# A change to a kernel

A Trainium2 kernel in raw Bass. Each change is traced through the code before it is run; then its result is given, and at the end why.

## The inputs

From the reference program:

~~~python
D_MODEL = 1024
BATCH = 1
SEQ = 256
DEPTH = 2
DEC_BATCH = 1
DEC_SEQ = 64
PAST_LEN = 128
CHUNK = 64
Q_BLOCK = 128
HEAD_DIM = 64
MIX_WIDTH = D_MODEL
H_MEM = 4
MEM_WIDTH = H_MEM * HEAD_DIM
SELF_WIDTH = MIX_WIDTH - MEM_WIDTH
H_A = SELF_WIDTH // (2 * HEAD_DIM)
H_B = SELF_WIDTH // HEAD_DIM
N_MEM = 256
N_BUCKETS = 32
REL_MAX_DIST = 128
D_FF = ((8 * D_MODEL // 3 + 127) // 128) * 128
N_A = DEPTH // 2
N_B = DEPTH - N_A
EPS = 1e-6
NEG_INF = -1e30
SCALE = HEAD_DIM ** -0.5
kernel_name = 'yoco_diff_fox_streaming_step'
~~~

The reference program's inputs, by name, type and shape:

~~~text
x_prompt: float32 [1, 256, 1024]
x_sample: float32 [1, 64, 1024]
mem_prompt: float32 [1, 256, 1024]
cache_a_k: float32 [1, 1, 128, 6, 2, 64]
cache_a_v: float32 [1, 1, 128, 6, 128]
cache_b_k: float32 [1, 128, 12, 64]
cache_b_v: float32 [1, 128, 12, 64]
cache_b_logf: float32 [1, 128, 12]
cache_mem_k: float32 [2, 1, 256, 4, 64]
cache_mem_v: float32 [2, 1, 256, 4, 64]
rel_table: float32 [32, 6]
g_ffn1: float32 [2, 1024]
w_ffn1_in: float32 [2, 1024, 5632]
w_ffn1_out: float32 [2, 2816, 1024]
g_attn: float32 [2, 1024]
g_ffn2: float32 [2, 1024]
w_ffn2_in: float32 [2, 1024, 5632]
w_ffn2_out: float32 [2, 2816, 1024]
w_out: float32 [2, 1024, 1024]
g_mem: float32 [2, 1024]
w_mkv: float32 [2, 1024, 512]
g_qm: float32 [2, 64]
g_km: float32 [2, 64]
w_in_a: float32 [1, 1024, 2560]
g_qa: float32 [1, 64]
g_ka: float32 [1, 64]
lam_q1: float32 [1, 64]
lam_k1: float32 [1, 64]
lam_q2: float32 [1, 64]
lam_k2: float32 [1, 64]
g_sub: float32 [1, 128]
w_in_b: float32 [1, 1024, 1024]
g_qb: float32 [1, 64]
g_kv: float32 [1024]
w_kv: float32 [1024, 1548]
b_f: float32 [12]
g_kb: float32 [64]
~~~

## The kernel

This version passes the check below. Parts that the changes do not touch are left out, as marked.

~~~python
import math
from contextlib import ExitStack
import concourse.bass as bass
import numpy as np
from concourse import mybir
F32 = mybir.dt.float32
F32R = mybir.dt.float32r
ALU = mybir.AluOpType
ACT = mybir.ActivationFunctionType
AX = mybir.AxisListType
P = 128
D = 1024
# ... lines 13 to 16 left out
R = ROWS_P + ROWS_S
HD = 64
H_A, H_B, H_MEM = 6, 12, 4
N_BUCKETS = 32
EPS = 1e-6
SCALE = HD ** -0.5
NEG = -1e30
LAM_INIT = 0.8 - 0.6 * math.exp(-0.3 * 0)
BLK = KD * 256
BLK_OUT = (KF // 2) * P
NREL = ROWS_P + P - 1
GAIN = {n: KD * i for i, n in enumerate(
    ["mem0", "mem1", "ffn1_0", "attn_0", "ffn2_0", "kv", "ffn1_1", "attn_1", "ffn2_1"])}
HGAIN = {n: 9 * KD + i for i, n in enumerate(
    ["qa", "ka", "qm0", "qm1", "km0", "km1", "qb", "kb", "sub"])}
NGAIN = 9 * KD + 9
STAGES = [("in0", 11, 44, KD), ("mkv0", 1, 4, KD), ("mkv1", 1, 4, KD), ("out0", 8, 8, 0), ("pa", 5, 20, KD), ("wo0", 2, 8, 0),
          ("in1", 11, 44, KD), ("out1", 8, 8, 0), ("kv", 3, 12, KD),
          ("in2", 11, 44, KD), ("out2", 8, 8, 0), ("pb", 2, 8, KD), ("wo1", 2, 8, 0),
          ("in3", 11, 44, KD), ("out3", 8, 8, 0)]
PAIR0, TILE0, XN0 = {}, {}, {}
_n = _t = _x = 0
for _name, _pairs, _tiles, _xs in STAGES:
    PAIR0[_name], TILE0[_name], XN0[_name] = _n, _t, _x
    _n, _t, _x = _n + _pairs, _t + _tiles, _x + _xs
NEXT = {a[0]: b[0] for a, b in zip(STAGES, STAGES[1:])}
KIND = {"mkv": BLK, "in": BLK, "out": BLK_OUT, "pa": BLK, "pb": BLK, "wo": BLK, "kv": BLK}
def block_size(stage):
    return KIND[stage.rstrip("0123456789")]
NORM = {"in0": 0, "mkv0": 1, "pa": 2, "in1": 3, "kv": 4, "pb": 5, "in3": 6}
HNORM = {"mkv0": (0, 2, 0), "mkv1": (1, 2, 2), "pa_k": (2, 6, 4), "pa_q": (3, 6, 10), "pa_m": (4, 2, 16),
         "sub": (5, 6, 18), "kv": (6, 6, 24), "pb_m": (7, 2, 30), "pb_q": (8, 6, 32)}
IN_MS = ("pa_q", "pb_m")
HEAD_FREE = {"mkv0": 0, "mkv1": 1, "pa_k": 2, "pa_q": 2, "pa_m": 3, "sub": 5, "kv": 6, "pb_m": 7, "pb_q": 7}
AUX0 = {"mkv0": 0}
AUX0["mkv1"] = AUX0["mkv0"] + 2 + 2
AUX0["pa_k"] = AUX0["mkv1"] + 2 + 2
AUX0["pa_q"] = AUX0["pa_k"] + 6
AUX0["pa_v"] = AUX0["pa_q"] + 4
AUX0["pa_q4"] = AUX0["pa_v"] + 5
AUX0["pa_m"] = AUX0["pa_q4"] + 2
AUX0["kv"] = AUX0["pa_m"] + 2
AUX0["dec"] = AUX0["kv"] + 1 + 6 + 1 + 6
AUX0["pb_m"] = AUX0["dec"] + 2
WF = KD * HD + HD
def offsets(sizes):
    at, table = 0, {}
    for name, n in sizes:
        table[name] = (at, n)
        at += n
    return table, at
EARLY_AT, EARLY = offsets([("gain", NGAIN), ("ones_d", 1), ("eps", 1), ("ident", P)])
SELECT_AT, SELECT = offsets([("selq", 14 + P), ("selo", 15 + P), ("spread", 8 * P)])
LATE_AT, LATE = offsets([("causal", 256), ("zero", 1), ("bf", H_B), ("clf", H_B)])
CHUNKED = [(0, 0, 0, 0, 64), (1, 0, 64, 128, 128), (2, 0, 192, 256, 192), (3, 1, 0, 512, 256), (4, 1, 256, 768, 192)]
SQUARE = [(0, 0, 0, 0, 128), (1, 0, 128, 128, 256), (0, 1, 0, 384, 128), (1, 1, 128, 512, 256), (2, 1, 384, 768, 192)]
SHARE = 96
def attention_units(layer):
    heads, memory = [], []
    for t in range(6):
        if layer == 0:
            heads.append(dict(kind="diff", tile=t, q=[t] * 5, segs=SQUARE,
                              turn=[(0, 0, 0), (128, 0, 128), (256, 0, 256), (768, 1, 384), (896, 1, 448)]))
            continue
        heads.append(dict(kind="fox", tile=t, q=[t] * 5, segs=CHUNKED,
                          turn=[(0, 0, 0), (128, 0, 128), (256, 0, 256), (384, 1, 0),
                                (512, 0, 384), (640, 1, 128), (768, 1, 256), (896, 1, 384)],
                          turned=(512, 512)))
    memory.append(dict(kind="mem_s", tile=6, q=[6, 7], segs=[(4, 0, 0, 0, 256), (4, 1, 0, 512, 256)],
                       turn=[(0, 0, 0), (128, 1, 0), (512, 0, 128), (640, 1, 128)], turned=(256, 256)))
    for t in (6, 7):
        memory.append(dict(kind="mem", tile=t, q=[t] * 4,
                           segs=[(c, c // 2, 256 * (c % 2), 256 * c, 256) for c in range(4)],
                           turn=[(0, 0, 0), (128, 1, 0), (256, 0, 128), (384, 1, 128),
                                 (512, 0, 256), (640, 1, 256), (768, 0, 384), (896, 1, 384)],
                           turned=(512, 512)))
    return memory + heads if layer else heads + memory
START = [(0, 1), (1, 2), (2, 4), (4, 6), (6, 8)]
LAST = len(START) - 1
HALF_AT = {3: 0, 4: 1}
ROW_BANK = [4, 5, 2, 3, 4, 5]
STORED = {"in1": 16 * 6, "in2": 16 * 7}
UNITS = [attention_units(0), attention_units(1)]
NU = len(UNITS[0])
EW = 1024
DEC = 832
DEC_HI = 640
def encoder_kernel(nc, a):
    ctx = ExitStack()
    with ctx:
        def sb(name, shape, dt=F32, where=ctx):
            return where.enter_context(nc.sbuf_tensor(name, shape, dt))
        def sem(name):
            return ctx.enter_context(nc.semaphore(name))
        raw = [sb(f"raw{s}", [P, BLK]) for s in range(2)]
        whi = [sb(f"whi{s}", [P, BLK], F32R) for s in range(2)]
        wlo = [sb(f"wlo{s}", [P, BLK], F32R) for s in range(2)]
        x = sb("x", [P, KD, R])
        with ExitStack() as region:
            ew12 = sb("ew12", [P, 2, EW], F32, region)
            sb("between", [P, EW], F32, region)
        xhi = sb("xhi", [P, KD, R], F32R)
        xlo = sb("xlo", [P, KD, R], F32R)
        with ExitStack() as region:
            hhi = sb("hhi", [P, KF, R], F32R, region)
            hlo = sb("hlo", [P, KF, R], F32R, region)
        with ExitStack() as region:
            wfs = sb("wfs", [P, WF], F32R, region)
        with ExitStack() as region:
            sb("below", [P, 14 * R], F32, region)
            dec = sb("dec", [P, DEC], F32R, region)
        qk = sb("qk", [P, 14, R])
        vT = sb("vT", [P, 6, R])
        mixhi = sb("mixhi", [P, KD, R], F32R)
        mixlo = sb("mixlo", [P, KD, R], F32R)
        with ExitStack() as region:
            sb("beneath", [P, 8 * R], F32, region)
            memt = sb("memt", [P, KD, N_MEM], F32, region)
        sb("under", [P, 8 * R])
        bias_s = sb("bias_s", [P, H_A, 192])
        dgq = sb("dgq", [P, 2, 4, P])
        minus = sb("minus", [P, P])
        sb("above", [P, 8 * R - H_A * 192 - 9 * P])
        rt0, rt1, rt2 = sb("rt0", [P, R]), sb("rt1", [P, R]), sb("rt2", [P, R])
        with ExitStack() as region:
            turns = sb("turns", [P, DEC + DEC_HI], F32R, region)
        with ExitStack() as region:
            gate = sb("gate", [P, 2, R], F32, region)
            silu = sb("silu", [P, 2, R], F32, region)
            up = sb("up", [P, 2, R], F32, region)
            hid = sb("hid", [P, 2, R], F32, region)
            lz = sb("lz", [P, 3, H_B], F32, region)
            lt = sb("lt", [P, 6, 3, H_B], F32, region)
            sq = sb("sq", [P, 2, R], F32, region)
            wf = sb("wf", [P, WF], F32, region)
        pt = sb("pt", [P, 2, EW])
        ew0 = sb("ew0", [P, EW])
        dg = sb("dg", [P, 2, HD])
        sb("beyond", [P, 2, 4, HD])
        idd = sb("idd", [P, HD])
# ... lines 157 to 189 left out
        gsub = sb("gsub", [P, 1])
        lam = sb("lam", [P, 4])
        nb = sb("nb", [P, 2, 5])
        sm = sb("sm", [P, 2, 5])
        rc = sb("rc", [P, 2, 5])
        lf = sb("lf", [P, 3, H_B])
        lf8 = sb("lf8", [P, 4, H_B])
        lf8_hi = sb("lf8_hi", [P, 3 * H_B + P], F32R)
        lf8_lo = sb("lf8_lo", [P, 3 * H_B + P], F32R)
        zT = qk[0:H_B, 13, :]
        scratch = nc.dram_tensor("bias_scratch", [64, H_A, NREL + 1], F32, kind="Internal").ap()
        pairs = [ctx.enter_context(nc.psum_tensor(f"pair{i}", [P, 1024], F32)) for i in range(2)]
        banks = [pairs[i // 2][:, 512 * (i % 2):512 * (i % 2) + 512] for i in range(4)]
        banks += [ctx.enter_context(nc.psum_tensor(f"bank{i}", [P, 512], F32)) for i in (4, 5)]
        aux = [banks[4], banks[5]]
        OB = ctx.enter_context(nc.psum_tensor("outs", [P, 1024], F32))
        MS, HS = OB[:, 0:512], OB[:, 512:1024]
        def part(array, offsets, name):
            o, n = offsets[name]
            return array[:, o:o + n]
        ident, gain, ones_d, epsc = (part(early, EARLY_AT, n) for n in ("ident", "gain", "ones_d", "eps"))
        selq, selo, spread = (part(select, SELECT_AT, n) for n in ("selq", "selo", "spread"))
        causal, zero, bfb, clf = (part(late, LATE_AT, n) for n in ("causal", "zero", "bf", "clf"))
        def out_tile_of(t):
            return qk[:, t if t < 6 else t + 6, :]
        def tile_a(j):
            return qk[:, 6 + j, :] if j < 6 else qk[:, j - 6, :] if j < 12 else vT[:, j - 12, :] if j < 18 else qk[:, j - 6, :]
        def tile_b(j):
            return qk[:, 6 + j, :] if j < 2 else qk[:, j - 2, :]
        def pair_of(column):
            return spread[:, column * P:(column + 1) * P]
        landed = [sem(f"landed{s}") for s in range(2)]
        hi_ready = [sem(f"hi_ready{s}") for s in range(2)]
        lo_ready = [sem(f"lo_ready{s}") for s in range(2)]
        half_used = sem("half_used")
        acc_ready = sem("acc_ready")
        acc_free = sem("acc_free")
        xn_hi = sem("xn_hi")
        xn_lo = sem("xn_lo")
        sq_ready = sem("sq_ready")
        ssum_step = sem("ssum_step")
        ms_ready = sem("ms_ready")
        root = sem("root")
        r_ready = sem("r_ready")
        hsq_ready = sem("hsq_ready")
        hsq_raw = sem("hsq_raw")
        hlo_ready = sem("hlo_ready")
        hstat = sem("hstat")
        hr_ready = sem("hr_ready")
        aux_ready = sem("aux_ready")
        aux_free = sem("aux_free")
        silu_out = sem("silu_out")
        hid_ready = sem("hid_ready")
        hh_ready = sem("hh_ready")
        hl_ready = sem("hl_ready")
        s_ready = sem("s_ready")
        s_taken = sem("s_taken")
        exp_done = sem("exp_done")
        rc_ready = sem("rc_ready")
        w_ready = sem("w_ready")
        w_first = sem("w_first")
# ... lines 251 to 256 stand in the diff
        o_taken = sem("o_taken")
        mix_hi = sem("mix_hi")
        mix_lo = sem("mix_lo")
        sub_row = sem("sub_row")
        sub_scaled = sem("sub_scaled")
        sub_hi = sem("sub_hi")
        sub_lo = sem("sub_lo")
        sub_rest = sem("sub_rest")
        zeroed = sem("zeroed")
        d_turns = sem("d_turns")
        dec_hi = sem("dec_hi")
        lf_step = sem("lf_step")
        lf_act = sem("lf_act")
        lf_ready = sem("lf_ready")
        wf_hi_ready = sem("wf_hi_ready")
        wf_lo_ready = sem("wf_lo_ready")
        lam_sum = sem("lam_sum")
        lam_exp = sem("lam_exp")
        trel_ready = sem("trel_ready")
        bias_in = sem("bias_in")
        dve_chain = sem("dve_chain")
        d_mem = sem("d_mem")
        d_piece = [sem(f"d_piece{q}") for q in range(LAST)]
        d_piece1 = [sem(f"d_piece1{q}") for q in range(LAST)]
        piece1_hi = sem("piece1_hi")
        ones_there = sem("ones_there")
        d_third = sem("d_third")
        first_half = sem("first_half")
        third_hi = sem("third_hi")
        third_lo = sem("third_lo")
        piece1_lo = sem("piece1_lo")
        piece_hi = sem("piece_hi")
        wo_half = sem("wo_half")
        kv_half = sem("kv_half")
        mkv_half = sem("mkv_half")
        hs_ready = sem("hs_ready")
        hs_free = sem("hs_free")
        wo_half_lo = sem("wo_half_lo")
        piece_lo = sem("piece_lo")
        d_early = sem("d_early")
        d_x = [sem(f"d_x{q}") for q in range(LAST + 1)]
        d_const = sem("d_const")
        d_cache_a = sem("d_cache_a")
        d_cache_b = sem("d_cache_b")
        d_scratch = sem("d_scratch")
        d_bias = sem("d_bias")
        d_out = sem("d_out")
        const_loads = [(select, a["select"]), (late, a["late"]), (hot, a["hot"]), (table, a["table"]),
                       (lamv, a["lamv"])]
        CONST = 16 * len(const_loads)
        weights = {"mkv0": a["w_mkv"][0:2], "mkv1": a["w_mkv"][2:4], "pa": a["w_in_a"], "pb": a["w_in_b"],
                   "kv": a["w_kv"], "wo0": a["w_out"][0:4], "wo1": a["w_out"][4:8],
                   "in0": a["w_ffn1_in"][0:22], "in1": a["w_ffn2_in"][0:22],
                   "in2": a["w_ffn1_in"][22:44], "in3": a["w_ffn2_in"][22:44],
                   "out0": a["w_ffn1_out"][0:16], "out1": a["w_ffn2_out"][0:16],
                   "out2": a["w_ffn1_out"][16:32], "out3": a["w_ffn2_out"][16:32]}
        block = ctx.enter_context(nc.Block())
        @block.sync
        def _(sp):
            def load_pair(stage, i, n):
                size = block_size(stage)
# ... lines 318 to 402 left out
        def _(pe):
# ... lines 404 to 439 left out
            def head_broadcast(hn, f0, w, tiles=None):
                idx, s_n, _ = HNORM[hn]
# ... lines 442 to 446 left out
            def turn_slot(f, src, blocks):
                wait_aux(f)
                for v, lo, n, at in blocks:
                    last = nc.tensor.transpose(aux[f % 2][0:n, at:at + P], src[:, v, lo:lo + n], ident[:])
                last.then_inc(aux_ready, 1)
            def turn_values(f0, src, tiles, chunks):
                f = f0
                for lo, n in chunks:
                    for v0 in range(0, tiles, 4):
                        turn_slot(f, src, [(v, lo, n, (v - v0) * P) for v in range(v0, min(v0 + 4, tiles))])
# ... lines 457 to 577 left out
                        if after:
                            after(2 * i + q)
                body(0, True)
                if after:
                    for i in range(1, 4):
                        body(i, False)
                else:
                    with pe.Fori(1, 4) as i:
                        body(i, False)
            def attention(layer):
                units, u0 = UNITS[layer], NU * layer
                def scores(i):
                    if i >= len(units):
                        return
                    unit, u = units[i], u0 + i
                    pair = banks[2 * (i % 2):2 * (i % 2) + 2]
                    if unit["kind"] == "diff":
                        square_scores(unit["tile"], pair, i, u)
                        return
                    last_of = {seg[1]: n for n, seg in enumerate(unit["segs"])}
                    for n, (c, b, at, _, keys) in enumerate(unit["segs"]):
                        first = n == 0 or unit["segs"][n - 1][1] != b
                        qt = unit["q"][n]
                        fox = unit["kind"] == "fox"
                        if first and i >= 2 and not fox:
                            pe.wait_ge(s_taken, 2 * (u - 2) + b + 1)
                        if fox and n == 0:
                            pe.wait_ge(s_taken, 2 * (u - 2) + 2)
                            for bank, lo, w in ((0, 0, 384), (1, 384, 448)):
                                mm(pair[bank][:, 0:w], pair_of(unit["tile"]), dec[:, lo:lo + w], start=True, stop=False)
                        t = unit["tile"]
                        for h in range(2):
                            own = slice(HD * h, HD * h + HD)
                            q = qk[own, qt if layer else qt + 6, 64 * c:64 * c + 64]
                            if fox:
                                keyed = [(kbT[own, t, 0:keys], 0)] if c < 4 else [
                                    (ckT[own, t, :], 0), (kbT[own, t, ROWS_P:R], PAST)]
                            elif unit["kind"] == "mem":
                                keyed = [(kmT[own, layer, t - 6, :], 0)]
                            else:
                                keyed = [(cmk[own, qt - 6, :], 0)]
                            for k, to in keyed:
                                last = mm(pair[b][own, at + to:at + to + k.shape[-1]], q, k, start=not fox,
                                          stop=not fox or last_of[b] == n and to == keyed[-1][1])
                        if last_of[b] == n:
                            last.then_inc(s_ready, 1)
                def square_scores(t, pair, i, u):
                    if i >= 2:
                        pe.wait_ge(s_taken, 2 * (u - 2) + 2)
                    own = [slice(0, HD), slice(HD, P)]
                    for at, rows, keys in ((0, slice(0, P), P), (P, slice(P, 2 * P), 2 * P)):
                        for h in range(2):
                            mm(pair[h][:, at:at + keys], qk[own[h], t, rows], qk[own[h], 6 + t, 0:keys],
                               start=True, stop=True)
                    sample = slice(ROWS_P, R)
                    for b, at, keyed in ((0, 384, lambda o: ckT[o, t, 0:SHARE]), (1, 384, lambda o: ckT[o, t, SHARE:PAST]),
                                         (1, 384 + PAST - SHARE, lambda o: qk[o, 6 + t, sample])):
                        for o in own:
                            k = keyed(o)
                            last = mm(pair[b][o, at:at + k.shape[-1]], qk[o, t, sample], k, start=True, stop=True)
                        if at != 384 or b == 0:
                            last.then_inc(s_ready, 1)
# ... lines 640 to 645 stand in the diff
                            if diff:
                                pe.wait_ge(w_ready, 2 * u + 1)
                            else:
                                pe.wait_ge(w_first, u - 5)
                            if layer == 0 or i >= 3:
                                pe.wait_ge(pads_clear, 3 * layer + min(i + 1 - 3 * layer, 3))
                            pe.wait_ge(aux_free, aux_by[layer][i])
                            if u >= 1:
                                pe.wait_ge(pt_first, u)
                                pe.wait_ge(pt_second, u)
                        if n == half and not diff:
                            pe.wait_ge(w_second, u - 5)
                        rows = ew[u % 3][:, at:at + P]
                        if diff and b == 1:
                            last = mm(aux[to // 256][:, to % 256:to % 256 + HD], rows, dg[:, u % 2, :],
                                      start=True, stop=True)
                        elif diff:
                            out, qt = aux[to // 256][:, to % 256:to % 256 + P], min(n, 1)
                            mm(out, rows, dgq[:, u % 2, qt, :], start=True, stop=False)
                            if n == 0:
                                pe.wait_ge(w_ready, 2 * u + 2)
                            last = mm(out, ew[u % 3][:, 384 + at:384 + at + P], dgq[:, u % 2, 2 + qt, :],
# ... lines 668 to 679 stand in the diff
                    two = [slice(0, HD), slice(HD, P)]
                    def weights_of(lo, n, h):
                        return w[:, lo:lo + n * P].rearrange("p (c e r) -> p c e r", c=n, e=2)[:, :, h, :]
# ... lines 683 to 693 stand in the diff
                                          start=c == 0, stop=c == 1)
# ... lines 695 to 700 stand in the diff
                                          start=start, stop=stop)
                    else:
                        q = HD
                        mm(OB[:, 0:4 * q], vrow[:, 0, own], w[:, 0:4 * q], start=True, stop=False)
                        mm(OB[:, 2 * q:4 * q], vrow[:, 1, own], w[:, 4 * q:6 * q], start=False, stop=True)
                        mm(OB[:, 4 * q:5 * q], cv[:, own], w[:, 6 * q:7 * q], start=True, stop=False)
                        last = mm(OB[:, 4 * q:5 * q], vrow[:, 2, own], w[:, 7 * q:8 * q], start=False, stop=True)
                    last.then_inc(av_done, 1)
                def sub_rows(tiles):
                    for t in tiles:
                        if t == 0:
                            pe.wait_ge(hr_ready, HNORM["sub"][0] + 1)
                            pe.wait_ge(s_taken, 18)
                        if t >= 4:
                            pe.wait_ge(sub_scaled, t - 3)
                        mm(banks[ROW_BANK[t]][:, 0:R], spread[:, HD * t:HD * t + 1].broadcast_to([P, P]),
                           rs[:, 0:R], start=True, stop=True).then_inc(sub_row, 1)
                def between():
                    pe.wait_ge(pt_first, u0 + step[0] + 1)
                    pe.wait_ge(pt_second, u0 + step[0] + 1)
                step = [0]
                def run_heads_first():
                    pe.wait_ge(acc_free, TILE0["pa"] + 20)
                    scores(1)
                    for i in range(len(units)):
                        step[0] = i
                        turns_of(i)
                        scores(i + 2)
                        if i == 0:
                            between()
                            head_broadcast("pa_q", AUX0["pa_q4"] + 1, R, [5])
                        if i in (2, 3):
                            between()
                            head_broadcast("pa_m", AUX0["pa_m"] + i - 2, R, [i - 2])
                        if i == 7:
                            head_stat("sub", 5, R)
                        values(i)
                        if i == 8:
                            sub_rows(range(4))
                        if i == 0:
                            head_stat("pa_m", 0, R)
                            head_stat("pa_m", 1, R)
                        if i == 2:
                            head_stat("sub", 0, R)
                        if 2 <= i <= 5:
                            head_stat("sub", i - 1, R)
                def query_row(j):
                    pe.wait_ge(hr_ready, HNORM["pb_q"][0] + 1)
                    if j:
                        pe.wait_ge(hs_free, j)
                    mm(HS[:, 0:R], pair_of(j), rs[:, 0:R], start=True, stop=True).then_inc(hs_ready, 1)
                def run_memory_first():
                    turns_of(0)
                    pe.wait_ge(acc_free, TILE0["pb"] + 8)
                    scores(1)
                    head_stat("pb_q", 4, R)
                    head_stat("pb_q", 5, R)
                    values(0)
                    scores(2)
                    turns_of(1)
                    query_row(0)
# ... lines 762 to 849 left out
            V_CHUNKS = [(0, P), (P, P), (256, 64)]
            pe.wait_ge(ones_there, 1)
            for _ in range(15):
# ... lines 853 to 882 left out
            scores_b, attention_b, _ = attention(1)
# ... lines 884 to 922 left out
            def tail_kv(i, j):
                f = AUX0["kv"] + 1
                if i == 1 and j < 3:
                    if j == 0:
                        pe.wait_ge(acc_free, TILE0["kv"] + 12)
                    lo, n = V_CHUNKS[j]
                    turn_slot(f + 2 * j, vT, [(v, lo, n, v * P) for v in range(4)])
                    turn_slot(f + 2 * j + 1, vT, [(v, lo, n, (v - 4) * P) for v in (4, 5)])
                if i == 1 and j == 3:
                    f += 6
                    wait_aux(f)
                    for c, lo in enumerate((0, 128, 192)):
                        last = nc.tensor.transpose(aux[f % 2][:, 16 * c:16 * c + H_B], zT[:, lo:lo + P],
# ... lines 936 to 977 left out
        def _(act):
# ... lines 979 to 988 left out
            def split_half(stage, q):
                slot, half = q // 2, slice(q % 2 * BLK // 2, (q % 2 + 1) * BLK // 2)
# ... lines 991 to 993 left out
                nc.scalar.activation(whi[slot][:, half], raw[slot][:, half], ACT.Copy
# ... lines 995 to 1070 left out
                        nc.scalar.activation(hhi[:, bass.ds(2 * i + c, 1), :], hid[:, c:c + 1, :], ACT.Copy
                                             ).then_inc(hh_ready, 1)
                if after:
                    for i in range(4):
                        body(i, None)
                        after(i)
                with act.Fori(4 if after else 0, 10) as i:
                    body(i, None)
                body(10, block_size(NEXT[stage]))
            def ffn_out(stage, gname, xn, after=None):
                n0, t0 = PAIR0[stage], TILE0[stage]
                def body(i, size):
                    for q in range(2):
                        d = 2 * i + q
                        nsz = size if (size is not None and q == 1) else BLK_OUT
                        if nsz:
                            split_hi(0, n0 + d + 1, nsz, half_used, hu0[stage] + d + 1)
                        last = isinstance(i, int) and d == 7
                        if nsz and not last:
                            split_hi(1, n0 + d + 1, nsz, acc_ready, t0 + d + 1)
                        if xn:
                            act.wait_ge(ssum_step, KD * NORM[xn] + d - 1)
                            act.wait_ge(acc_free, t0 + d + 1)
                            settle()
                            nc.scalar.activation(xhi[:, bass.ds(d, 1), :], x[:, bass.ds(d, 1), :],
                                                 ACT.Identity, scale=gain[:, bass.ds(GAIN[gname] + d, 1)]
                                                 ).then_inc(xn_hi, 1)
                            nc.scalar.activation(sq[:, q, :], x[:, bass.ds(d, 1), :].rearrange("p o r -> p (o r)"),
                                                 ACT.Square).then_inc(sq_ready, 1)
                        if nsz and last:
                            split_hi(1, n0 + d + 1, nsz, acc_ready, t0 + d + 1)
                if after:
                    for i in range(3):
                        body(i, None)
                        after(2 * i + 1)
                else:
                    with act.Fori(0, 3) as i:
                        body(i, None)
                body(3, block_size(NEXT[stage]) if stage in NEXT else 0)
            def mix_out(stage, layer, gname, xn):
                n0, t0 = PAIR0[stage], TILE0[stage]
                for j in range(8):
                    pair, slot, col = j // 4, (j // 2) % 2, j % 2
                    if j == 0:
                        split_hi(0, n0 + 1, BLK, acc_ready, t0 + 2)
                    act.wait_ge(acc_free, t0 + j + 1)
                    input_hi(x[:, j, :], xhi[:, j, :], gname, j)
                    stream_square(NORM[xn], j, x[:, j, :], R)
                    if col == 1 and j > 1:
                        split_hi(slot, n0 + pair + 1, BLK, acc_ready, t0 + j + 1)
            def attention(layer):
                units, u0 = UNITS[layer], NU * layer
                def exps(i, bank):
                    if i >= len(units):
                        return
                    unit, u = units[i], u0 + i
                    act.wait_ge(s_taken, 2 * u + bank + 1)
                    for n, (_, b, _, at, keys) in enumerate(unit["segs"]):
                        if b == bank:
                            v = ew[u % 3][:, at:at + keys]
                            last = nc.scalar.activation(v, v, ACT.Exp, bias=nb[:, u % 2, n:n + 1], scale=-1.0,
                                                        accum_out=sm[:, u % 2, n:n + 1])
# ... lines 1133 to 1139 stand in the diff
                    nc.scalar.activation(pt[:, u % 2, 0:w], aux[0][:, 0:w], ACT.Copy).then_inc(pt_first, 1)
                def out_hi(i):
                    unit, u = units[i], u0 + i
                    t = unit["tile"]
                    act.wait_ge(o_taken, u + 1)
                    if unit["kind"] == "diff":
                        head_square("sub", t, out_tile_of(t), R)
                    elif unit["kind"] == "mem_s":
                        nc.scalar.activation(mixhi[:, 6:8, ROWS_P:R], qk[:, 12:14, ROWS_P:R], ACT.Copy
                                             ).then_inc(mix_hi, 1)
                    else:
                        w = R if unit["kind"] == "fox" else ROWS_P
                        nc.scalar.activation(mixhi[:, t, 0:w], out_tile_of(t)[:, 0:w], ACT.Copy
                                             ).then_inc(mix_hi, 1)
                def sub_tiles_hi(tiles):
                    for t in tiles:
                        act.wait_ge(sub_scaled, t + 1)
                        nc.scalar.activation(mixhi[:, t, :], out_tile_of(t), ACT.Copy).then_inc(sub_hi, 1)
                def first_exps():
                    exps(0, 0)
                    exps(0, 1)
                def out_copy(i):
                    unit, u = units[i], u0 + i
                    act.wait_ge(av_done, u + 1)
                    if unit["kind"] == "mem_s":
                        dst, o = qk[:, 12:14, ROWS_P:R], OB[:, 0:P].rearrange("p (c r) -> p c r", c=2)
                    else:
                        w = R if unit["kind"] == "fox" else ROWS_P
                        dst, o = out_tile_of(unit["tile"])[:, 0:w], OB[:, 0:w]
                    nc.scalar.activation(dst, o, ACT.Copy).then_inc(o_taken, 1)
# ... lines 1170 to 1175 stand in the diff
                    for i in range(len(units)):
                        if i < 7:
                            exps(i + 1, 1)
                        copy_first(i)
                        if i == 7:
                            exps(8, 1)
                            head_root("sub", R)
                        if 1 <= i < 7:
                            out_hi(i - 1)
                        if i == 1:
                            head_root("pa_m", R)
                        exps(i + 2, 0)
                        if i in HALF_AT:
                            split_half("wo0", HALF_AT[i])
                        if i == 8:
                            copy_rest(8)
                    out_hi(6)
                    out_hi(7)
                    split_half("wo0", 2)
                    out_hi(8)
                    sub_tiles_hi(range(6))
                    split_half("wo0", 3)
                def run_memory_first():
                    copy_first(0)
                    exps(1, 0)
                    exps(1, 1)
                    head_root("pb_q", R)
                    copy_first(1)
                    copy_rest(1)
                    out_hi(0)
                    exps(2, 0)
                    exps(2, 1)
                    out_copy(1)
                    out_hi(1)
                    exps(3, 0)
                    exps(3, 1)
                    copy_first(2)
                    copy_rest(2)
                    exps(4, 0)
                    out_copy(2)
                    out_hi(2)
                    for i in range(3, len(units)):
                        if i < 7:
                            exps(i + 1, 1)
                        if i >= 4:
                            out_copy(i - 1)
                        copy_first(i)
                        if i == 7:
                            exps(8, 1)
                        if i >= 4:
                            out_hi(i - 1)
                        if 4 <= i < 6:
                            split_half("wo1", i - 4)
                        exps(i + 2, 0)
                        if i == 7:
                            split_half("wo1", 2)
                            split_half("wo1", 3)
                    out_hi(len(units) - 1)
                return first_exps, run_memory_first if layer else run_heads_first
            hu0 = {"out0": 0, "out1": 8, "out2": 16, "out3": 24}
            act.dma_start(early[:], a["early"]).then_inc(d_early, 16)
            act.dma_start(raw[1][:, 0:256], weights["in0"][1][:, 0:256]).then_inc(d_piece1[0], 16)
# ... lines 1238 to 1315 left out
            def decays_hi(j):
# ... lines 1317 to 1319 left out
                for q, (lo, w) in enumerate(((0, 384), (384, 448))):
                    f = AUX0["dec"] + q
                    act.wait_ge(aux_ready, f + 1)
                    nc.scalar.activation(dec[0:H_B, lo:lo + w], aux[f % 2][0:H_B, 0:w], ACT.Copy
# ... lines 1324 to 1331 left out
        def _(dve):
# ... lines 1333 to 1344 left out
            def split_half(stage, q):
                slot, half = q // 2, slice(q % 2 * BLK // 2, (q % 2 + 1) * BLK // 2)
# ... lines 1347 to 1351 left out
                tt(wlo[slot][:, half], raw[slot][:, half], f32(whi[slot][:, half]), ALU.subtract
# ... lines 1353 to 1361 left out
            def row_norm(stage, w):
                v, half = newton(MS[:, 0:w], P, w, (rt0, rt1, rt2))
                stt(out=r[:, 0:w], in0=v, scalar=-3.0, in1=half, op0=ALU.add, op1=ALU.mult).then_inc(r_ready, 1)
                dve.wait_ge(r_ready, NORM[stage] + 1)
            def head_root(hn, w, tmp=(rt0, rt1, rt2)):
                src = MS if hn in IN_MS else HS
                v, half = newton(src[0:64, 0:w], 64, w, tmp)
                val = tmp[0]
                stt(out=val[0:64, 0:w], in0=v, scalar=-3.0, in1=half, op0=ALU.add, op1=ALU.mult)
                link(stt(out=rs[0:64, 0:w], in0=v, scalar=-3.0, in1=half, op0=ALU.add, op1=ALU.mult))
# ... lines 1372 to 1380 left out
            def take_values(f0, tiles, chunks, dst):
                f = f0
                for c, (_, n) in enumerate(chunks):
# ... lines 1384 to 1394 left out
            def input_lo(src, at, k, w, lo=xlo, hi=xhi):
                stt(out=lo[:, k, 0:w], in0=src, scalar=gain[:, at:at + 1], in1=f32(hi[:, k, 0:w]),
                    op0=ALU.mult, op1=ALU.subtract).then_inc(xn_lo, 1)
            def inputs_lo(stage, gname, src, w, lo=xlo, hi=xhi, tiles=range(KD)):
                for k in tiles:
                    dve.wait_ge(xn_hi, XN0[stage] + k + 1)
                    input_lo(src(k), GAIN[gname] + k, k, w, lo, hi)
# ... lines 1402 to 1508 left out
            def attention(layer):
                units, u0 = UNITS[layer], NU * layer
                def maxima(i, bank):
# ... lines 1512 to 1514 left out
                    if bank == 0 and u >= 3:
                        dve.wait_ge(pt_ready, u - 2)
                    dve.wait_ge(s_ready, 2 * u + bank + 1)
                    for n, (c, b, at, to, keys) in enumerate(unit["segs"]):
# ... lines 1519 to 1522 left out
                        if unit["kind"] == "diff" and c == 2:
# ... lines 1524 to 1526 left out
                        elif unit["kind"] == "diff":
                            add = bias8[:, unit["tile"], 128 - 128 * c:128 - 128 * c + keys]
                        elif unit["kind"] == "fox":
# ... lines 1530 to 1536 left out
                def invert(i, bank, scaled=False):
# ... lines 1538 to 1544 left out
                    if (unit["kind"] == "diff" or bank == 1) and not scaled:
# ... lines 1546 to 1548 left out
                    for n in own:
                        _, _, _, at, keys = unit["segs"][n]
# ... lines 1551 to 1553 left out
                def invert_both(i):
# ... lines 1555 to 1559 left out
                    for n, (_, bank, _, at, keys) in enumerate(unit["segs"]):
# ... lines 1561 to 1564 left out
                def copy_second(i):
                    unit, u = units[i], u0 + i
                    dve.wait_ge(pt_ready, u + 1)
                    if u >= 2:
                        dve.wait_ge(av_done, u - 1)
                    if unit["kind"] == "diff":
                        dst, src = pt[:, u % 2, 256:512], aux[1][:, 0:256]
                    else:
                        w = unit["turned"][1]
                        dst, src = pt[:, u % 2, 512:512 + w], aux[1][:, 0:w]
                    nc.vector.tensor_copy(dst, src).then_inc(pt_second, 1)
                def out_tile(i):
# ... lines 1577 to 1579 left out
                    if unit["kind"] == "mem_s":
                        dst, o = qk[:, 12:14, ROWS_P:R], OB[:, 0:P].rearrange("p (c r) -> p c r", c=2)
                    else:
                        w = R if unit["kind"] in ("fox", "diff") else ROWS_P
# ... lines 1584 to 1835 left out
            def decays_lo(j):
                if j != 3:
                    return
                for q, (lo, w) in enumerate(((0, 384), (384, 448))):
                    f = AUX0["dec"] + q
                    dve.wait_ge(dec_hi, q + 1)
                    tt(dec[32:32 + H_B, lo:lo + w], aux[f % 2][0:H_B, 0:w], f32(dec[0:H_B, lo:lo + w]), ALU.subtract
# ... lines 1843 to 1858 left out
        def _(pool):
# ... lines 1860 to 1885 left out
            def clear_pads(n, pads=(64, 448, 960)):
                for lo in pads:
                    last = nc.gpsimd.memset(ew[n][:, lo:lo + 64], 0.0)
                last.then_inc(pads_clear, 1)
            def attention(layer):
                units, u0 = UNITS[layer], NU * layer
                def normalise(i):
# ... lines 1893 to 1895 left out
                    if unit["kind"] == "diff":
                        if u >= 2:
                            pool.wait_ge(pt_ready, u - 1)
# ... lines 1899 to 1912 left out
                    for n, (_, b, _, at, keys) in enumerate(unit["segs"]):
# ... lines 1914 to 1917 left out
                def out_lo(i):
                    unit, u = units[i], u0 + i
                    t = unit["tile"]
                    if unit["kind"] == "diff":
                        return
                    pool.wait_ge(mix_hi, 3 * layer + i - (6 if layer == 0 else 0) + 1)
                    if unit["kind"] == "mem_s":
                        nc.gpsimd.tensor_tensor(mixlo[:, 6:8, ROWS_P:R], qk[:, 12:14, ROWS_P:R],
                                                mixhi[:, 6:8, ROWS_P:R].bitcast(F32), ALU.subtract).then_inc(mix_lo, 1)
                    else:
                        w = R if unit["kind"] == "fox" else ROWS_P
# ... lines 1929 to 1950 left out
                def run_memory_first():
                    for i in range(len(units)):
                        if 3 <= i < 6:
                            pool.wait_ge(pt_ready, u0 + i - 2)
# ... lines 1955 to 1977 left out
            for half in range(2):
                own = slice(64 * half, 64 * half + 64)
                for dst, first, w in ((bias8, 127 - 64 * half, 256), (bias_s, 127, 192)):
# ... lines 1981 to 2002 left out
def _t5_bucket(rel):
    half = N_BUCKETS // 2
    exact = half // 2
    n = np.abs(rel)
    nf = np.maximum(n, 1).astype(np.float32)
    large = exact + (np.log(nf / np.float32(exact)) / np.float32(math.log(128 / exact))
                     * np.float32(half - exact)).astype(np.int32)
    return np.where(rel > 0, half, 0) + np.where(n < exact, n, np.minimum(large, half - 1))
def _constants():
# ... lines 2012 to 2016 left out
    def turn(first, middle, keys):
        j, k = first + p[:, None], np.arange(keys)[None, :]
        return ((j > k).astype(f) - (j > middle).astype(f)) * (j >= 0)
    chunks = [turn(0, 64 * c + 32, 64 * c + 64) for c in range(4)] + [turn(0, 160, 192)]
    new = turn(64, 160, 192)
    new[0:64] = 0.0
    turns = np.concatenate(chunks + [turn(P, 64 * c + 32, 64 * c + 64) for c in (2, 3)] + [new], axis=1)
# ... lines 2024 to 2082 left out
def kernel(**inputs):
# ... lines 2084 to 2087 left out
    aps = {k[3:]: nc.dram_tensor(k, v.shape, F32, kind="ExternalInput").ap() for k, v in arrays.items()}
    aps.update({k: nc.dram_tensor(k, s, F32, kind="ExternalOutput").ap() for k, s in OUTPUTS.items()})
# ... lines 2090 to 2105 left out
~~~

## The check

Each version is built for the chip and then run in the instruction-level simulator with its race detector on. The run must end, and the outputs must be finite and agree with the reference within bounds. A version can fail by a data race, a semaphore race, a deadlock, NaN or inf, wrong values, a read of memory that it has not written, or a refusal by the build. The simulator fills memory that was never written with NaN and refuses most reads of bytes that still belong to an earlier tile. The race detector takes semaphore waits and drains, with what follows from them, as order. Queue order serves between TensorE's matmuls and transposes, except in the row-tile case below; on another engine it does not order a compute instruction's write after an earlier compute instruction's read, whatever the distance. It also counts as data races, when nothing orders them, two engines on one PSUM bank and 32-partition quadrant, reads included; two matmuls from different row tiles of one tiling mode into one bank and quadrant; and two Pool instructions in which different Q7 cores both read or both write the same 16 partitions, the cores being counted from each operand's start partition. A wait on an engine's compute instruction covers its earlier compute instructions. Most reads of SBUF or PSUM bytes last written under another tensor's name are refused, padding included.

## Change 1, to the kernel above

~~~diff
--- before.py
+++ after.py
@@ -251,6 +251,7 @@
         pads_clear = sem("pads_clear")
         w_second = sem("w_second")
         pt_ready = sem("pt_ready")
+        turned_first = sem("turned_first")
         pt_first = sem("pt_first")
         pt_second = sem("pt_second")
         av_done = sem("av_done")
@@ -640,6 +641,7 @@
                 def turns_of(i):
                     unit, u = units[i], u0 + i
                     diff = unit["kind"] == "diff"
+                    firsts = sum(b == 0 for _, b, _ in unit["turn"])
                     for n, (at, b, to) in enumerate(unit["turn"]):
                         half = len(unit["turn"]) // 2
                         if n == 0:
@@ -668,12 +670,15 @@
                                       start=False, stop=True)
                         else:
                             last = nc.tensor.transpose(aux[b][:, to:to + P], rows, ident[:])
+                            if n == firsts - 1:
+                                last.then_inc(turned_first, 1)
                     last.then_inc(pt_ready, 1)
                 def values(i):
                     unit, u = units[i], u0 + i
                     t, w = unit["tile"], pt[:, u % 2, :]
                     pe.wait_ge(pt_first, u + 1)
-                    pe.wait_ge(pt_second, u + 1)
+                    if unit["kind"] == "diff":
+                        pe.wait_ge(pt_second, u + 1)
                     if u >= 1:
                         pe.wait_ge(o_taken, u)
                     own = slice(t * P, (t + 1) * P)
@@ -683,11 +688,15 @@
                     if unit["kind"] == "mem_s":
                         for q in range(2):
                             for c in range(2):
+                                if c == 1 and q == 0:
+                                    pe.wait_ge(pt_second, u + 1)
                                 for h in range(2):
                                     last = mm(OB[two[h], q * HD:(q + 1) * HD], cmv[:, c, q * P + h * HD:q * P + (h + 1) * HD],
                                               weights_of(512 * c + q * P, 1, h), start=c == 0, stop=c == 1)
                     elif unit["kind"] == "mem":
                         for c in range(2):
+                            if c == 1:
+                                pe.wait_ge(pt_second, u + 1)
                             for h in range(2):
                                 at = (t - 6) * P + h * HD
                                 last = mm(OB[two[h], 0:256], vm[:, layer, c, at:at + HD], weights_of(512 * c, 4, h),
@@ -695,6 +704,8 @@
                     elif unit["kind"] == "fox":
                         for v, out, lo, n, start, stop in ((vrow[:, 0], 0, 0, 4, True, False), (vrow[:, 1], 2, 4, 2, False, True),
                                                            (cv, 4, 6, 1, True, False), (vrow[:, 2], 4, 7, 1, False, True)):
+                            if lo == 4:
+                                pe.wait_ge(pt_second, u + 1)
                             for h in range(2):
                                 at = t * P + h * HD
                                 last = mm(OB[two[h], out * HD:(out + n) * HD], v[:, at:at + HD], weights_of(lo * P, n, h),
@@ -1133,7 +1144,10 @@
                     last.then_inc(exp_done, 1)
                 def copy_first(i):
                     unit, u = units[i], u0 + i
-                    act.wait_ge(pt_ready, u + 1)
+                    if unit["kind"] == "diff":
+                        act.wait_ge(pt_ready, u + 1)
+                    else:
+                        act.wait_ge(turned_first, u - 5)
                     if u >= 2:
                         act.wait_ge(av_done, u - 1)
                     w = 256 if unit["kind"] == "diff" else unit["turned"][0]
@@ -1170,6 +1184,7 @@
                 def copy_rest(i):
                     unit, u = units[i], u0 + i
                     lo, w = 512, unit["turned"][1]
+                    act.wait_ge(pt_ready, u + 1)
                     nc.scalar.activation(pt[:, u % 2, lo:lo + w], aux[1][:, 0:w], ACT.Copy).then_inc(pt_second, 1)
                 def run_heads_first():
                     exps(1, 0)
~~~

### Trace

1. The hunks in order.
 - A new semaphore `turned_first` is added.
 - `turns_of` computes `firsts`, the number of entries of `unit["turn"]` whose second field is 0.
 - In the transpose branch, entry `n == firsts - 1` increments `turned_first`. This touches `aux[0]`, `aux[1]` (banks 4 and 5).
 - `values` keeps its early `pt_second` wait only for "diff".
 - The "mem_s", "mem" and "fox" branches get `pt_second` waits before their second-half matmuls (`OB`, `pt`).
 - `copy_first` waits on `turned_first, u - 5` for kinds other than "diff". It reads `aux[0]` and writes `pt`.
 - `copy_rest` gains the `pt_ready, u + 1` wait. It reads `aux[1]`.

2. Counting `turned_first`. Layer 0 holds diff units u=0..5, then mem_s u=6, mem u=7, mem u=8. Layer 1 returns `memory + heads`: mem_s u=9, mem u=10, 11, fox u=12..17. Diff units take the `elif diff` or `if diff and b == 1` branches, so they never reach the new increment. Unit 6 brings the count to 1 and the wait asks for 6-5=1; u=9 asks for 4, u=17 asks for 12. Each unit passes `n == firsts - 1` once. All increments are on TensorE. The count matches, as `w_first, u - 5` does in the same function.

3. Does one instruction now carry two increments? For mem_s, `firsts` is 2, so the increment is at n=1 while `pt_ready` is on n=3. For mem and fox, `firsts` is 4, so n=3 against n=7. They are different instructions, which closes this.

4. Is entry `firsts - 1` really the last transpose into `aux[0]`? The loop runs in list order, `for n, (at, b, to) in enumerate(unit["turn"])`. The mem_s list is `[(0, 0, 0), (128, 1, 0), (512, 0, 128), (640, 1, 128)]`. By hand:
 - n=0 writes `aux[0][:, 0:128]`.
 - n=1 writes `aux[1][:, 0:128]` and increments `turned_first`.
 - n=2 first waits on `w_second, u - 5` (half=2), then writes `aux[0][:, 128:256]`.
 - n=3 writes `aux[1][:, 128:256]` and increments `pt_ready`.
 The index is right only if all bank-0 entries come first, and they do not. `firsts` is a count, while the last bank-0 entry is at n=2.

5. The other kinds. For mem the b fields run 0,1,0,1,0,1,0,1. The increment comes at n=3 (`(384, 1, 128)`), and n=4 (`(512, 0, 256)`) and n=6 (`(768, 0, 384)`) still write `aux[0]` columns 256 to 511. For fox the b fields run 0,0,0,1,0,1,1,1. The increment is at n=3 (`(384, 1, 0)`), and n=4 (`(512, 0, 384)`) still writes `aux[0][:, 384:512]`. Every non-diff unit has at least one bank-0 transpose after the signal.

6. What does ScalarE read on that signal? `nc.scalar.activation(pt[:, u % 2, 0:w], aux[0][:, 0:w], ACT.Copy)` with `w = unit["turned"][0]`: 256 for mem_s, 512 for mem and fox. At u=6 it reads columns 0 to 255, including 128 to 255 that n=2 writes. The two touch the same bytes in the same bank on all four quadrants.

7. Does anything else order that copy after n=2 at u=6? ScalarE in `run_heads_first` at i=6 does `exps(7, 1)` and then `copy_first(6)`. `exps(7, 1)` waits `s_taken` for 2*7+2=16, which needs the scores of unit 7. TensorE issues those by `scores(i + 2)` at i=5, before `turns_of(6)`, so that says nothing about n=2. The `av_done, u - 1` wait asks for 5, which is the values of unit 4, earlier still. `exps(8, 0)` needs `scores(8)`, issued after `turns_of(6)`, but it stands after `copy_first(6)` on ScalarE. The former `pt_ready, u + 1` wait, which covered n=3 and everything before it, is gone from this path.

8. Could the opposite order hold, with n=2 always after the copy? TensorE waits before n=2 on `w_second` only. At n=0 its waits are on `w_first`, `aux_free`, `pt_first, u` and `pt_second, u`; the last two concern unit 5. None asks for `pt_first` of unit 6. `w_second` tells of the weights' second half, and no printed line ties it to the copy of unit 6. An order copy-then-transpose would in any case leave columns 128 to 255 stale in `pt`. The order needed for right values is absent on both sides.

9. What the hardware notes say: the Trainium skill's PSUM page states that a TensorE write and a ScalarE access to one bank and quadrant at the same time collide, and that the chip raises an error instead of stalling. It advises guarding by bank. Here even the exact bytes overlap, so a data race is the finding.

10. The moved `pt_second` waits in `values`. Fox order is `vrow[:, 0]` with lo=0, n=4, reading `pt` 0 to 511, then lo=4, 6, 7. The wait stands at lo=4, before the first read of columns from 512 on. In mem, c=0 reads 0 to 511 and c=1 waits. In mem_s, c=0 with q=0 reads 0 to 127, then the wait at c=1, q=0 precedes column 512; q=1 with c=0 reads 128 to 255, under `pt_first`. All reads of the second half are guarded.

11. Is a deadlock opened by those moves? `copy_rest(i)` follows `copy_first(i)` on ScalarE and needs `pt_ready, u + 1`. TensorE gives that at the end of `turns_of(i)`, before `values(i)`, and `turns_of(i)` does not wait for unit i's copies. At u=8 it asks for 9, the ninth increment. No cycle appears in the printed lines. The new `pt_ready` wait also guards `aux[1]` correctly, and `copy_second` keeps its own.

12. Is `pt` reuse still safe? `copy_first` keeps `av_done, u - 1` for u>=2, and `last.then_inc(av_done, 1)` is on the final matmul of `values`. That covers the reads two units back.

13. Weighing. Counting, `values` and `copy_rest` hold. The fault is the position of the `turned_first` increment: `firsts - 1` indexes an interleaved list, so it fires on a bank-1 transpose with a bank-0 one outstanding. It is first met at u=6, between the ScalarE copy of `aux[0][:, 0:256]` and the transpose into `aux[0][:, 128:256]`. No wait orders them on any schedule, so the race detector should report it before stale values could matter in an output comparison. The forecast is a data race on PSUM.

Verdict before the run: it fails with a data race (chance of passing: 3 in 100).

### Result

The version failed with a data race.

~~~text
PsumBankConflict: PSUM bank conflict (core 0): Activation READ(bank4) and the earlier PE WRITE(bank4) both use PSUM bank 4, partitions 0-31, and nothing orders them: the earlier instruction is PE instruction #2512 and engine Activation is only synchronized with PE instructions through #2511.
Prior Instruction I-2790 :  PE Matmult wait:S[w_second]>=1 out=[dt.float32@bank4_set+128:[[512, 128], [1, 128]]] in=[dt.float32@early_set+83:[[211, 128], [1, 128]], dt.float32@ew0_set+512:[[1024, 128], [1, 128]]] start_tensor_calc=True stop_tensor_calc=True is_transpose=True tile_size=(128, 128) tile_position=(0, 0) 
Current Instruction I-7100 : ACT Activation wait:S[av_done]>=5 out=[dt.float32@pt_set:[[2048, 128], [1, 256]]] in=[dt.float32@bank4_set:[[512, 128], [1, 256]], 0, 1, 0] func=ActivationFunctionType.Copy  update:S[pt_first]++1
~~~

## Trying a fix

Steps 4 to 7 found this fault: PE instruction #2512 is n=2 of unit 6, writing bank 4 from column 128, while `turned_first` covers only #2511. The signal must sit on the last bank-0 entry; reordering `turn` instead would disturb the `half` split behind `w_second`.

~~~diff
--- before.py
+++ after.py
@@ -642,5 +642,5 @@
                     unit, u = units[i], u0 + i
                     diff = unit["kind"] == "diff"
-                    firsts = sum(b == 0 for _, b, _ in unit["turn"])
+                    firsts = max(n + 1 for n, (_, b, _) in enumerate(unit["turn"]) if b == 0)
                     for n, (at, b, to) in enumerate(unit["turn"]):
                         half = len(unit["turn"]) // 2
~~~

The increment moves to n=2 for mem_s, n=6 for mem and n=4 for fox, each before the final `pt_ready` transpose, so counts stay one per unit. Only bank-1 transposes remain when ScalarE reads `aux[0]`. Each signal also follows the `w_second` wait, which keeps that order for later ScalarE work. The risk is a left-out line that relied on the former full `pt_ready` wait; it seems small. Chance of passing: 88 in 100.

The patched version passed the check.

The pass confirms, in the simulator, that moving the signal cures the fault; the patched version was not run on a chip. The signal covers every bank-0 transpose that the copy reads, and with them the bank-1 transposes issued before it. For "mem_s" and "mem" one bank-1 transpose remains after the signal, for "fox" three. The `max` line mends all three kinds. The moved `pt_second` waits were not tested alone.

## Why change 1 failed

The rule comes from the message and the PSUM page: two engines on one bank and quadrant need an order, and a signal on a compute instruction covers that instruction and its engine's compute instructions before it. Before the change, `act.wait_ge(pt_ready, u + 1)` covered all of a unit's transposes. A run on a chip can go wrong when the two accesses meet: a collision error and wrong reads, and the copy may also take columns not yet written.

The trace in hindsight. The forecast was right. Step 4 decided it, by walking the "mem_s" list; step 7 showed that no other ScalarE wait covers the write.

Step 8 is false in its list: at n=0 "its waits are on `w_first`, `aux_free`, `pt_first, u` and `pt_second, u`" leaves out `pe.wait_ge(pads_clear, ...)`, which runs for layer 0. That wait does not touch the finding. Step 8's word on `w_second` rested on left-out lines. The pass of the patched version, with the `values` and `copy_rest` edits kept, agrees with steps 10 to 12 in the simulator.

To carry over. When a semaphore is moved to an earlier instruction chosen by a count, list the entries in issue order and check that none after that index still writes a PSUM bank and quadrant that the waiter reads, unless another wait orders the two. In an interleaved list, take the index of the last such write, not the number of them.
